# A change to a kernel

A Trainium2 kernel in raw Bass. Each change is traced through the code before it is run; then its result is given, and at the end why.

## The inputs

From the reference program:

~~~python
D_MODEL = 1024
BATCH = 1
SEQ = 256
DEPTH = 2
DEC_BATCH = 8
DEC_SEQ = 4
PAST_LEN = 1024
PAGE_SIZE = 128
HEAD_DIM = 64
MIX_W = D_MODEL
N_HEADS = MIX_W // HEAD_DIM
GLA_HEADS = N_HEADS // 4
GM_HEADS = N_HEADS // 4
SB_HEADS = N_HEADS - GLA_HEADS - GM_HEADS
GLA_W = GLA_HEADS * HEAD_DIM
GM_W = GM_HEADS * HEAD_DIM
SB_W = SB_HEADS * HEAD_DIM
GLA_LOWRANK = 16
GLA_TAU = 16.0
GLA_CHUNK = 64
GM_CHUNK = 128
SB_BLOCK = 128
SB_BIAS_INIT = -6.0
D_FF = ((8 * D_MODEL // 3 + 127) // 128) * 128
N_COND = 9
MACARON_W = 0.5
EPS = 1e-6
IN_COLS = 4 * GLA_W + GLA_LOWRANK + 2 * GM_W + 3 * SB_W
kernel_name = "hymba_gla_gmlp_stickbreak_macaron_decode"
_drawn_inputs = setup_inputs
def setup_inputs(seed: int = 0) -> dict:
    key = jax.random.key(seed)
    ks = jax.random.split(key, 26)
    f32 = jnp.float32
    nrm = lambda k, shape, s: jax.random.normal(k, shape, f32) * s
    n_pages = PAST_LEN // PAGE_SIZE
    n_used = DEC_BATCH * n_pages
    n_pool = n_used + max(1, n_used // 4)
    perm = jax.random.permutation(ks[0], n_pool)
    page_table = perm[:n_used].reshape(DEC_BATCH, n_pages).astype(jnp.int32)
    return {
        "x_prompt": nrm(ks[1], (BATCH, SEQ, D_MODEL), 1.0),
        "x_sample": nrm(ks[2], (DEC_BATCH, DEC_SEQ, D_MODEL), 1.0),
        "c_prompt": nrm(ks[3], (BATCH, D_MODEL), 1.0),
        "c_sample": nrm(ks[4], (DEC_BATCH, D_MODEL), 1.0),
        "cache_sb_k": nrm(ks[5], (DEPTH, n_pool, PAGE_SIZE, SB_HEADS, HEAD_DIM), 1.0),
        "cache_sb_v": nrm(ks[6], (DEPTH, n_pool, PAGE_SIZE, SB_HEADS, HEAD_DIM), 1.0),
        "state_gla": nrm(ks[7], (DEPTH, DEC_BATCH, GLA_HEADS, HEAD_DIM, HEAD_DIM), 1.0),
        "page_table": page_table,
        "cond_w": nrm(ks[8], (DEPTH, D_MODEL, N_COND * D_MODEL), 0.5 * D_MODEL ** -0.5),
        "cond_b": nrm(ks[9], (DEPTH, N_COND * D_MODEL), 0.02),
        "norm_pre": 1.0 + nrm(ks[10], (DEPTH, 3, D_MODEL), 0.05),
        "norm_post": 1.0 + nrm(ks[11], (DEPTH, 3, D_MODEL), 0.05),
        "ffn_w_in": nrm(ks[12], (DEPTH, 2, D_MODEL, 2 * D_FF), D_MODEL ** -0.5),
        "ffn_w_out": nrm(ks[13], (DEPTH, 2, D_FF, D_MODEL), D_FF ** -0.5),
        "mix_w_in": nrm(ks[14], (DEPTH, D_MODEL, IN_COLS), D_MODEL ** -0.5),
        "mix_w_out": nrm(ks[15], (DEPTH, MIX_W, D_MODEL), MIX_W ** -0.5),
        "gla_w_gate2": nrm(ks[16], (DEPTH, GLA_LOWRANK, GLA_W), GLA_LOWRANK ** -0.5),
        "gla_b_gate": nrm(ks[17], (DEPTH, GLA_W), 0.1),
        "gla_norm": 1.0 + nrm(ks[18], (DEPTH, GLA_W), 0.05),
        "gm_ln_w": 1.0 + nrm(ks[19], (DEPTH, GM_W), 0.05),
        "gm_ln_b": nrm(ks[20], (DEPTH, GM_W), 0.02),
        "gm_ws": nrm(ks[21], (DEPTH, GM_HEADS, GM_CHUNK, GM_CHUNK), GM_CHUNK ** -0.5),
        "gm_bs": 1.0 + nrm(ks[22], (DEPTH, GM_HEADS, GM_CHUNK), 0.1),
        "sb_bias": SB_BIAS_INIT + nrm(ks[23], (DEPTH, SB_HEADS), 0.5),
    }
def setup_inputs(seed=0):
    import zlib
    import numpy as np
    out = dict(_drawn_inputs(seed))
    spreads = {}
    factors = {'gla_norm': 17.945,
     'gm_ln_b': 2.938,
     'sb_bias': 38.304,
     'cache_sb_k': 8.0,
     'cache_sb_v': 8.0,
     'gm_bs': 4.346}
    for name, (base, spread) in spreads.items():
        noise = np.random.default_rng([zlib.crc32(name.encode()), seed]).standard_normal(out[name].shape)
        drawn = base * np.exp(spread * noise) if base else spread * noise
        out[name] = __import__('jax').numpy.asarray(drawn.astype(out[name].dtype))
    for name, factor in factors.items():
        out[name] = (out[name] * factor).astype(out[name].dtype)
    return out
~~~

## The kernel

This version passes the check below. Parts that the changes do not touch are left out, as marked.

~~~python
from contextlib import ExitStack
import numpy as np
import concourse.bass as bass
from concourse import mybir
F32 = mybir.dt.float32
F32R = mybir.dt.float32r
I32 = mybir.dt.int32
ALU = mybir.AluOpType
ACT = mybir.ActivationFunctionType
ds = bass.ds
P = 128
# ... lines 12 to 18 stand in the diff
    def at(self, layer, k):
        return layer * self.per_layer + (self.start + k)
def decoder_step(nc, x_prompt, x_sample, c_prompt, c_sample, cache_sb_k, cache_sb_v, state_gla,
# ... lines 22 to 25 left out
    L, NPOOL, PAGE, SBH, HD = cache_sb_k.shape
    D = x_prompt.shape[2]
    NP = x_prompt.shape[1]
    B, TS = x_sample.shape[:2]
# ... lines 30 to 35 stand in the diff
    NPG = page_table.shape[1]
    GH = state_gla.shape[2]
    GW = GH * HD
# ... lines 39 to 43 left out
    PT_ = NP // P
    PR = SBH // 2
    GP = GH // 2
# ... lines 47 to 53 stand in the diff
    N_IN, N_OUT, N_MI, N_MO = FB, 2 * KB, NF // 2, KB // 2
    POS_IN = [0, N_IN + N_OUT + N_MI + N_MO]
    POS_OUT = [N_IN, POS_IN[1] + N_IN]
    POS_MI = N_IN + N_OUT
    POS_MO = POS_MI + N_MI
    NW = POS_OUT[1] + N_OUT
    NCH = 3 * D // 256
# ... lines 61 to 65 left out
    YB_OUT = [0, KB + 2 + N_MO + 2]
    YB_MO = KB + 2
    ctx = ExitStack()
    with ctx:
        sems = []
        def signal(name, per_layer=1, start=0):
            s = Signal(ctx.enter_context(nc.semaphore(name)), per_layer, start)
            sems.append(s)
            return s
        BASE = 16512
        TOP = 229344
        at = [BASE]
        def tile(name, shape, dt=F32, offset=None):
            words = int(np.prod(shape[1:]))
            here = at[0] if offset is None else offset
            t = nc.alloc_sbuf_tensor_at(name, shape, dt, offset=here)
            if offset is None:
                at[0] += -(-words * 4 // 32) * 32
            assert here + words * 4 <= TOP, (name, here, words)
            return t
        raw = tile("raw", [P, 2, 2048])
        w_hi = tile("w_hi", [P, 2, 2048], F32R)
        w_lo = tile("w_lo", [P, 2, 2048], F32R)
        direct = tile("direct", [P, 4, 2048])
        X = tile("X", [P, KB, T])
        y_region = at[0]
        Y = tile("Y", [P, KB, T])
        a_region = at[0]
        a_hi = tile("a_hi", [P, KB, T], F32R)
        a_lo = tile("a_lo", [P, KB, T], F32R)
        a_end = at[0]
        M = tile("M", [P, 3, NF, NC])
        cT = tile("cT", [P, KB, 32])
# ... lines 99 to 106 stand in the diff
        suffix = tile("suffix", [P, P])
        causal = tile("causal", [P, P])
# ... lines 109 to 115 left out
        pages = tile("pages", [1, B * NPG], I32)
# ... lines 117 to 123 left out
        eps = tile("eps", [P, 1])
# ... lines 125 to 132 left out
        xsq = tile("xsq", [P, KB, T], F32, shared)
# ... lines 134 to 136 left out
        at[0] = shared
# ... lines 138 to 141 left out
        gt = [tile(f"gt{i}", [P, GP, T]) for i in range(4)]
# ... lines 143 to 147 left out
        S = tile("S", [P, 2, GP, P])
# ... lines 149 to 154 left out
        at[0] = g0
# ... lines 156 to 162 left out
        at[0] = a_region
# ... lines 164 to 167 left out
        dm = tile("dm", [P, GP, T])
# ... lines 169 to 177 left out
        PS = ctx.enter_context(nc.psum_tensor("PS", [P, 8, 512], F32))
# ... lines 179 to 181 left out
        lo_done = signal("lo_done", 2 * NW, 4)
        w_used = signal("w_used", NW, 2)
# ... lines 184 to 195 left out
        mod_ready = signal("mod_ready", 3, 1)
        gu_free = signal("gu_free", 2 * (N_IN + 2))
        silu_done = signal("silu_done", 2 * N_IN)
        h_ready = signal("h_ready", 2 * N_IN)
# ... lines 200 to 212 stand in the diff
        lrw_ready = signal("lrw_ready")
        pool_past = signal("pool_past", 7)
# ... lines 215 to 232 left out
        gm_std = signal("gm_std")
# ... lines 234 to 258 left out
        o_std = signal("o_std")
# ... lines 260 to 295 left out
        def _(sp):
            def weights(l, pos, j, slot, parts):
                sp.wait_ge(lo_done.sem, lo_done.at(l, 2 * pos - 2) + 2 * j)
                for h, src in enumerate(parts):
# ... lines 300 to 308 stand in the diff
                weights(l, POS_OUT[n], q, slot, [
                    ffn_w_out[l, n, r * P:(r + k) * P, ds(m * P, P)].rearrange("(k p) c -> p k c", p=P)
# ... lines 311 to 314 left out
            def room(l, dp, c):
                sp.wait_ge(direct_used.sem, direct_used.at(l, dp - 3) + c)
            def cond_load(lc, i, c, slot):
                for k in range(4):
                    r0 = (slot % 2) * (D // 2) + k * P
                    src = cond_w[lc, r0:r0 + P, ds(i * 3 * D + c * 1024 + (slot // 2) * 512, 512)]
                    sp.dma_start(direct[:, slot, 512 * k:512 * k + 512], src).then_inc(direct_in[slot].sem, 16)
            def cond(lc, l, i, c, slot):
                room(l, DP_C[i], c * 4 + slot)
                cond_load(lc, i, c, slot)
# ... lines 325 to 345 stand in the diff
                            ffn_out(l, n, i * 2 + s // 2, s % 2, s % 2, i * 4 + s)
                            cond(*conds_out, i, s)
                    with sp.Fori(NCH // 4, N_OUT // 4) as i:
                        for s in range(4):
                            ffn_out(l, n, i * 2 + s // 2, s % 2, s % 2, i * 4 + s)
                else:
                    with sp.Fori(0, N_OUT // 4) as i:
                        for s in range(4):
                            ffn_out(l, n, i * 2 + s // 2, s % 2, s % 2, i * 4 + s)
            sp.dma_start(pages[:, :], page_table.rearrange("b n -> (b n)").unsqueeze(0)).then_inc(rows_in.sem, 16)
            sp.dma_start(ctok[0:1, :], c_prompt).then_inc(rows_in.sem, 16)
            sp.dma_start(ctok[1:NC, :], c_sample).then_inc(rows_in.sem, 16)
            for layer in range(L):
                for r, n, src in ((V_CB, 72, cond_b[layer].rearrange("(r p) -> r p", p=P)),
# ... lines 360 to 364 left out
                                  (V_LB, 2, gm_ln_b[layer].rearrange("(r p) -> r p", p=P))):
                    sp.dma_start(vrow[r:r + n, layer, :], src).then_inc(rows_in.sem, 16)
# ... lines 367 to 372 stand in the diff
                    cond_load(0, 0, i, s)
            sp.wait_ge(rows_in.sem, ROWS * 16)
            with sp.Fori(0, L) as l:
# ... lines 376 to 383 left out
                    mix(l, mix_w_out, POS_MO, s, s, s * 256)
                page_loop(l, cache_sb_k, DP_K)
# ... lines 386 to 392 stand in the diff
            sp.dma_start(y_sample.rearrange("b t d -> (b t) d"), xtok[0:NS, 2, :]).then_inc(y_out.sem, 16)
            sp.wait_ge(y_out.sem, 48)
        @block.tensor
        def _(pe):
            def products(out, slot, word, src_hi, src_lo, k0, n, begins, ends):
                for i in range(n):
                    at_ = word + i * P
                    whi, wlo = w_hi[:, slot, at_:at_ + P], w_lo[:, slot, at_:at_ + P]
                    hi, lo = src_hi[:, k0 + i, :], src_lo[:, k0 + i, :]
                    pe.matmul(out, whi, hi, start=begins and i == 0, stop=False)
                    pe.matmul(out, whi, lo, start=False, stop=False)
                    last = pe.matmul(out, wlo, hi, start=False, stop=ends and i == n - 1)
                return last
            cond_sums = PS[:, 6:8, :].rearrange("p a b -> p (a b)")
            def cond_chunk(l, x, dp, c, slot):
                k = direct_in[slot]
                pair, half = divmod(slot, 2)
# ... lines 410 to 413 left out
                if half == 0:
                    if l is None:
                        pe.wait_ge(cond_copied.sem, c * 2 + pair + 1)
                    else:
                        pe.wait_ge(cond_copied.sem, cond_copied.at(l, 6 * x - 1 + pair) + c * 2)
# ... lines 419 to 424 left out
                last.then_inc(direct_used.sem, 1)
            def cond_turn():
# ... lines 427 to 432 stand in the diff
                for h in range(2):
                    pe.wait_ge(lo_done.sem, lo_done.at(l, 2 * pos + h + 1) + 2 * j)
                    if h == 0:
                        pe.wait_ge(gu_free.sem, gu_free.at(l, n * (N_IN + 2) + 1) + j)
                    last = products(PS[:, 2 * h + par, 0:T], par, 1024 * h, a_hi, a_lo, 0, KB, True, True)
                last.then_inc(w_used.sem, 1)
            def out_chunk(l, n, q, s):
                pos = POS_OUT[n]
                par, part, bank = s % 2, s % 2, (s // 2) % 2
                for h, (k, cnt) in enumerate(((0, 6), (6, 5))):
                    pe.wait_ge(lo_done.sem, lo_done.at(l, 2 * pos + h + 1) + 2 * q)
                    last = products(PS[:, bank, 0:T], par, 1024 * h, h_hi, h_lo, 11 * part + k, cnt,
                                    part == 0 and h == 0, part == 1 and h == 1)
                last.then_inc(w_used.sem, 1)
            def ffn(l, n, cond_in, cond_out):
# ... lines 448 to 455 stand in the diff
                with pe.Fori(NCH // 2, NCH // 2 + 3) as i:
# ... lines 457 to 463 left out
                yb = YB_OUT[n]
# ... lines 465 to 495 left out
                group(NG - 1, False, turn=bool(cond_out))
# ... lines 497 to 503 stand in the diff
                return (slice(i * P, i * P + P), P) if i < PT_ else (slice(NP, T), NS)
# ... lines 505 to 520 left out
            for g in range(SG):
                last = pe.matmul(PS[:, 2, g * NS:g * NS + NS],
                                 row_query[:, g, :, :, :, :].rearrange("k a b c d -> k (a b c d)"),
# ... lines 524 to 530 stand in the diff
                for s in range(4):
# ... lines 532 to 534 left out
            with pe.Fori(0, L) as l:
                ffn(l, 0, (0, DP_C[1]), (1, DP_C[2]))
                seam_squares(l, 0)
# ... lines 538 to 549 stand in the diff
                    pe.matmul(PS[:, 7, 0:T], lrw_hi[:, k, :], a_hi[:, k, :], start=k == 0, stop=False)
                    pe.matmul(PS[:, 7, 0:T], lrw_hi[:, k, :], a_lo[:, k, :], start=False, stop=False)
                    last = pe.matmul(PS[:, 7, 0:T], lrw_lo[:, k, :], a_hi[:, k, :], start=False, stop=k == KB - 1)
                last.then_inc(lr_sum.sem, 1)
                pe.wait_ge(mix_evac.sem, mix_evac.at(l, N_MI + 2))
# ... lines 555 to 579 left out
                with pe.Fori(0, SG) as i:
# ... lines 581 to 589 left out
                    def score(n):
                        pe.wait_ge(kt_ready.sem, kt_ready.at(l, n + 1) + 4 * NPG * i)
                        smp, page = divmod(n, NPG)
# ... lines 593 to 717 left out
                for g in range(2):
# ... lines 719 to 724 left out
                    for p in range(2):
                        top = snf[:, 512 * p:512 * p + 512]
                        low = snf[:, 1024 + 256 * p:1024 + 256 * p + 256]
                        pe.matmul(PS[:, p, :], suffix[:, :], top, start=True, stop=False)
                        pe.matmul(PS[:, p, :].rearrange("p (h q) -> p h q", h=2)[:, :, P:NP], ones[:, :],
                                  low, start=False, stop=True)
# ... lines 731 to 745 left out
                with pe.Fori(0, SG) as i:
# ... lines 747 to 752 left out
                    for smp in range(4):
                        for q in range(2):
                            slot = (2 * smp + q) % 4
                            k = direct_in[slot]
                            pe.wait_ge(k.sem, k.at(l, DP_V // 4 + 1 + smp // 2) * 64 + 128 * i)
                            for t in range(4):
                                page = 4 * q + t
# ... lines 760 to 803 left out
        def _(act):
            def split(l, pos, i, s, kind="in"):
                for h, (at_, n) in enumerate(halves(kind)):
                    k = raw_in[s][h]
                    act.wait_ge(k.sem, k.at(l, pos // 2 + 1) * 16 + i * 16)
                    if h == 0:
                        act.wait_ge(w_used.sem, w_used.at(l, pos + s - 1) + 2 * i)
                    act.activation(w_hi[:, s, at_:at_ + n], raw[:, s, at_:at_ + n], ACT.Copy)\
                        .then_inc(hi_done.sem, 1)
            def ffn(l, n, after):
                pos, out = POS_IN[n], POS_OUT[n]
                def silu(j, s):
                    act.wait_ge(w_used.sem, w_used.at(l, pos + 1) + j)
                    act.wait_ge(gu_free.sem, gu_free.at(l, n * (N_IN + 2) + 1) + j)
                    act.activation(sg[:, s, :], PS[:, s, 0:T], ACT.Silu).then_inc(silu_done.sem, 1)
                with act.Fori(0, N_IN // 2 - 1) as i:
                    for s in range(2):
                        split(l, pos, i + 1, s)
                        silu(i * 2 + s, s)
                for s in range(2):
                    split(l, out, 0, s, "out")
# ... lines 825 to 830 stand in the diff
                                   PS[:, s:s + 1, 0:T], ACT.Copy)
                    act.activation(ysq[:, s, :], PS[:, s, 0:T], ACT.Square).then_inc(yb_free.sem, 1)
                with act.Fori(0, KB // 2 - 1) as i:
                    for g in range(2):
                        for s in range(2):
                            split(l, out, 2 * i + 1 + g, s, "out")
                        evac(2 * i + g, g)
# ... lines 838 to 864 stand in the diff
            act.activation(cT[:, :, 0:NC], PS[:, 0, 0:KB * NC].rearrange("p (k c) -> p k c", c=NC), ACT.Copy)
# ... lines 866 to 876 stand in the diff
                act.wait_ge(zeroed.sem, zeroed.at(l, 1))
                act.activation(lrw_hi[:, :, 0:LR], lr_raw[:, :, :], ACT.Copy).then_inc(lrw_round.sem, 1)
                act.sem_inc(mix_evac.sem, 2)
                def mix_read(j, s):
                    act.wait_ge(w_used.sem, w_used.at(l, POS_MI + 1) + j)
                    out = Fm[:, 2 * j:2 * j + 2, :] if isinstance(j, int) else Fm[:, ds(2 * j, 2), :]
                    act.activation(out, PS[:, 2 * s:2 * s + 2, 0:T], ACT.Copy).then_inc(mix_evac.sem, 1)
# ... lines 884 to 891 left out
                act.activation(lr[:, :], PS[0:LR, 7, 0:T], ACT.Copy).then_inc(lr_ready.sem, 1)
                for i in range(3):
                    n = P if i < PT_ else NS
# ... lines 895 to 903 stand in the diff
                act.activation(gt[1][:, :, :], gt[1][:, :, :], ACT.Ln, bias=1.0).then_inc(gate_l.sem, 1)
# ... lines 905 to 907 left out
                act.activation(gt[1][:, :, :], gt[2][:, :, :], ACT.Exp, scale=1.0 / TAU).then_inc(gate_e.sem, 1)
# ... lines 909 to 912 left out
                act.activation(row_bias[:, :], PS[:, 6, 0:1], ACT.Copy).then_inc(bias_got.sem, 1)
                act.drain()
                act.wait_ge(zeroed.sem, zeroed.at(l, 2))
                with act.Fori(0, SG) as i:
# ... lines 917 to 920 left out
                    for n in range(4 * NPG):
                        act.wait_ge(kt_t.sem, kt_t.at(l, n + 1) + 4 * NPG * i)
# ... lines 923 to 925 left out
                    act.activation(z[:, ds(i, 1), 0:NOLD], PS[:, 0:2, :].rearrange("p a b -> p (a b)").unsqueeze(1),
                                   ACT.Identity, scale=HD ** -0.5, bias=row_bias[:, :])
                    act.activation(z[:, ds(i, 1), NOLD:], PS[:, 2:3, 0:NS], ACT.Identity,
# ... lines 929 to 937 stand in the diff
                        act.activation(a, a, ACT.Exp)
                    act.drain()
# ... lines 940 to 944 left out
                for p in range(PR):
                    act.wait_ge(zp_sum.sem, zp_sum.at(l, p + 1))
                    for h in range(2):
                        b_ = sbb[:, 2 * p + h:2 * p + h + 1]
                        act.activation(zp0[:, 2 * p + h, :], PS[:, 6, NP * h:NP * h + NP], ACT.Identity,
                                       scale=HD ** -0.5, bias=b_)
                        last = act.activation(zp1[:, 2 * p + h, :], PS[:, 7, P * h:P * h + P], ACT.Identity,
                                              scale=HD ** -0.5, bias=b_)
# ... lines 953 to 963 left out
                with act.Fori(0, SG) as i:
# ... lines 965 to 972 left out
                    for h in range(2):
                        r = slice(64 * h, 64 * h + 64)
                        for smp in range(4):
                            o = PS[r, 5, smp * P:smp * P + P].rearrange("d (p c) -> d p c", p=PR)
                            at_ = 8 * smp + TS * h
                            act.activation(Y[r, 4:8, ds(i * 4 * TS + (NP + TS * smp), TS)], o[:, :, at_:at_ + TS],
                                           ACT.Copy)
                act.drain()
                act.wait_ge(gla_done.sem, gla_done.at(l, 1))
                act.wait_ge(op_evac.sem, op_evac.at(l, PR))
                act.activation(a_hi[:, :, :], Y[:, :, :], ACT.Copy).then_inc(heads_round.sem, 1)
                act.sem_inc(yb_free.sem, 2)
# ... lines 985 to 999 stand in the diff
                n = P if i < PT_ else NS
# ... lines 1001 to 1004 left out
        def _(dve):
            tt, ts_, stt, cp = dve.tensor_tensor, dve.tensor_scalar, dve.scalar_tensor_tensor, dve.tensor_copy
            def split(l, pos, i, s, kind="in"):
                for h, (at_, n) in enumerate(halves(kind)):
                    dve.wait_ge(hi_done.sem, hi_done.at(l, 2 * (pos + s) + h + 1) + 4 * i)
                    tt(w_lo[:, s, at_:at_ + n], raw[:, s, at_:at_ + n], w_hi[:, s, at_:at_ + n],
                       ALU.subtract).then_inc(lo_done.sem, 1)
# ... lines 1012 to 1014 left out
            def modulation(i, v):
# ... lines 1016 to 1020 left out
                dve.drain()
                stt(m[:, KB:2 * KB, :], m[:, KB:2 * KB, :], 1.0, col(V_PRE + KB * i, KB), ALU.add, ALU.mult)
                stt(m[:, 2 * KB:, :], m[:, 2 * KB:, :], 1.0 if i == 1 else 0.5, col(V_POST + KB * i, KB),
                    ALU.mult, ALU.mult).then_inc(mod_ready.sem, 1)
            def sample(t, k0=0, k1=KB):
                return t[:, k0:k1, NP:T].rearrange("p k (b t) -> p k b t", t=TS)
            def per_sample(i, k0):
# ... lines 1028 to 1064 stand in the diff
                def hidden(j, s):
                    dve.wait_ge(silu_done.sem, silu_done.at(l, n * N_IN + 1) + j)
                    at_ = slice(j, j + 1) if isinstance(j, int) else ds(j, 1)
                    tt(hf[:, s:s + 1, :], sg[:, s:s + 1, :], PS[:, 2 + s:3 + s, 0:T], ALU.mult)\
                        .then_inc(gu_free.sem, 1)
                    dve.drain()
                    cp(h_hi[:, at_, :], hf[:, s:s + 1, :])
                    dve.drain()
                    tt(h_lo[:, at_, :], hf[:, s:s + 1, :], h_hi[:, at_, :], ALU.subtract)\
                        .then_inc(h_ready.sem, 1)
                i_in = 1 if n == 0 else 0
                with dve.Fori(0, NCH // 4) as i:
                    for s in range(4):
                        split(l, pos, i * 2 + (s // 2 + 1), s % 2)
                        hidden(i * 4 + s, s % 2)
                        if s >= 2:
                            copy_sums(direct_used.at(l, DP_C[i_in]), i, s - 2)
                with dve.Fori(NCH // 2, N_IN // 2 - 1) as i:
                    for s in range(2):
                        split(l, pos, i + 1, s)
                        hidden(i * 2 + s, s)
                for s in range(2):
                    split(l, out, 0, s, "out")
                    hidden(N_IN - 2 + s, s)
                dve.wait_ge(cond_t.sem, cond_t.at(l, 1 if n == 0 else 3))
                modulation(i_in, (lambda a, k: vec[:, a:a + k]) if n == 0 else (lambda a, k: vecs[:, L - 1, a:a + k]))
                with dve.Fori(0, KB // 2 - 1) as i:
                    for g in range(2):
                        for s in range(2):
                            split(l, out, 2 * i + 1 + g, s, "out")
                        if n == 0:
# ... lines 1096 to 1104 stand in the diff
            dve.sem_inc(lo_done.sem, 4)
            dve.sem_inc(w_used.sem, 2)
# ... lines 1107 to 1109 left out
            for i in range(3):
                n = P if i < PT_ else NS
                for g in range(2):
                    src = PS[:, 2 + 2 * i + g, :].rearrange("p (k t) -> p k t", k=4)
                    last = cp(X[:, 4 * g:4 * g + 4, P * i:P * i + n], src[:, :, 0:n])
            last.then_inc(start_copied.sem, 1)
# ... lines 1116 to 1132 stand in the diff
                    .then_inc(lrw_ready.sem, 1)
                with dve.Fori(0, N_MI // 2 - 1) as i:
# ... lines 1135 to 1138 left out
                dve.wait_ge(mix_evac.sem, mix_evac.at(l, N_MI + 2))
# ... lines 1140 to 1157 left out
                dve.drain()
                ts_(gt[2][:, :, :], gt[0][:, :, :], 0.0, None, ALU.min)
                dve.drain()
                stt(gt[1][:, :, :], gt[2][:, :, :], 2.0, gt[0][:, :, :], ALU.mult, ALU.subtract)\
                    .then_inc(gate_n.sem, 1)
# ... lines 1163 to 1171 stand in the diff
                               vec[:, V_LB + j:V_LB + j + 1], ALU.mult, ALU.add)
                last.then_inc(vn_f.sem, 1)
                dve.wait_ge(gate_l.sem, gate_l.at(l, 1))
                tt(gt[0][:, :, :], gt[2][:, :, :], gt[1][:, :, :], ALU.subtract)
                dve.drain()
# ... lines 1177 to 1179 left out
                dve.drain()
# ... lines 1181 to 1271 left out
                for j in range(GP):
# ... lines 1273 to 1277 left out
                    dve.drain()
# ... lines 1279 to 1283 left out
                    last.then_inc(s0_new.sem, 1)
                    if j == 0:
# ... lines 1286 to 1293 stand in the diff
                    last = stt(Y[:, j, :], gt[0][:, j, :], vec[:, V_GN + j:V_GN + j + 1], Fm[:, GG + j, :],
                               ALU.mult, ALU.mult)
                last.then_inc(gla_done.sem, 1)
                dve.drain()
                dve.wait_ge(z_free.sem, z_free.at(l, SG + 1))
                tt(z[:, :, NOLD:], z[:, :, NOLD:], new_mask[:, :, :], ALU.add)
                dve.drain()
                ts_(sm[:, :, :], z[:, :, :], TOP_Z, None, ALU.min).then_inc(sp_n.sem, 1)
# ... lines 1302 to 1322 left out
                for g in range(2):
# ... lines 1324 to 1331 left out
                    tt(z1.rearrange("p h q -> p (h q)"), z1.rearrange("p h q -> p (h q)"),
                       PS[:, 2, :], ALU.subtract).then_inc(c_sub.sem, 1)
# ... lines 1334 to 1339 left out
                dve.drain()
                dve.wait_ge(heads_round.sem, heads_round.at(l, 1))
# ... lines 1342 to 1354 stand in the diff
                pool.drain()
                return pool.affine_select(out=t, in_=src, compare_op=op, fill=fill, base=base,
# ... lines 1357 to 1398 left out
            def after(sig, l, k):
# ... lines 1400 to 1453 left out
def kernel(**inputs):
# ... lines 1455 to 1457 left out
    depth, _, _, sb_heads, hd = a["cache_sb_k"].shape
    batch, seq, d = a["x_prompt"].shape
    dec, dseq, _ = a["x_sample"].shape
# ... lines 1461 to 1473 left out
~~~

## The check

Each version is built for the chip and then run in the instruction-level simulator with its race detector on. The run must end, and the outputs must be finite and agree with the reference within bounds. A version can fail by a data race, a semaphore race, a deadlock, NaN or inf, wrong values, a read of memory that it has not written, or a refusal by the build. The simulator fills memory that was never written with NaN and refuses most reads of bytes that still belong to an earlier tile.

## Change 1, to the kernel above

~~~diff
--- before.py
+++ after.py
@@ -12,7 +12,7 @@
 EPS = 1e-6
 MASKED = -1e30
 TOP_Z = 30.0
-SOFTPLUS_TABLES = "natural_log_exp_and_others"
+LOG_TABLES = "natural_log_exp_and_others"
 class Signal:
     def __init__(self, sem, per_layer, start=0):
         self.sem, self.per_layer, self.start = sem, per_layer, start
@@ -30,6 +30,7 @@
     NS = B * TS
     T = NP + NS
     KB = D // P
+    KP = KB // 2
     FF = ffn_w_out.shape[2]
     FB = FF // P
     NC = 1 + B
@@ -47,7 +48,7 @@
     SG = B // 4
     NOLD = NPG * PAGE
     NKEY = NOLD + NS
-    assert (D, NP, NS, FB, NPG, PAGE, PR, GP, PT_) == (1024, 256, 32, 22, 8, 128, 4, 2, 2)
+    assert (L, D, NP, NS, FB, NPG, PAGE, PR, GP, PT_) == (2, 1024, 256, 32, 22, 8, 128, 4, 2, 2)
     GQ, GK, GV, GG, MU, MV, SK, SQ, SV = 0, 2, 4, 6, 8, 10, 12, 16, 20
     NF = 24
     LRC = 4 * GW
@@ -99,8 +100,7 @@
         vecs = tile("vecs", [P, L, P])
         vec = tile("vec", [P, P])
         V_CB, V_PRE, V_POST, V_GB, V_GN, V_LW, V_LB = 0, 72, 96, 120, 122, 124, 126
-        std = tile("std", [P, T])
-        rstd = tile("rstd", [P, T])
+        rstd = tile("rstd", [P, 2, T])
         ident = tile("ident", [P, P])
         ones = tile("ones", [P, P])
         head_ones = tile("head_ones", [P, P])
@@ -200,13 +200,14 @@
         yb_free = signal("yb_free", 2 * (KB + 2) + (N_MO + 2))
         ssy_done = signal("ssy_done", 3)
         std_y = signal("std_y", 3)
-        x_upd = signal("x_upd", 3 * KB)
-        x_sq = signal("x_sq", 3 * KB, KB)
+        x_upd = signal("x_upd", 3 * KP)
+        x_sq = signal("x_sq", 3 * KP, KP)
+        x_scaled = signal("x_scaled", 3, 1)
         ssx_done = signal("ssx_done", 3, 1)
         std_x = signal("std_x", 3)
-        a_f32 = signal("a_f32", 3 * KB)
-        a_round = signal("a_round", 3 * KB)
-        a_ready = signal("a_ready", 3 * KB)
+        a_f32 = signal("a_f32", 3 * KP)
+        a_round = signal("a_round", 3 * KP)
+        a_ready = signal("a_ready", 3 * KP)
         mix_evac = signal("mix_evac", N_MI + 2)
         zeroed = signal("zeroed", 2)
         lrw_round = signal("lrw_round")
@@ -300,9 +301,10 @@
                     n = src.shape[1] * src.shape[2]
                     dst = raw[:, slot, 1024 * h:1024 * h + n].rearrange("p (k c) -> p k c", c=P)
                     sp.dma_start(dst, src).then_inc(raw_in[slot][h].sem, 16)
-            def ffn_in(l, n, j, slot):
-                cols = [ffn_w_in[l, n, :, ds(j * P + h * FF, P)] if not isinstance(j, int)
-                        else ffn_w_in[l, n, :, j * P + h * FF:j * P + h * FF + P] for h in (0, 1)]
+            def ffn_in(l, n, j, slot, source=None):
+                source = l if source is None else source
+                cols = [ffn_w_in[source, n, :, ds(j * P + h * FF, P)] if not isinstance(j, int)
+                        else ffn_w_in[source, n, :, j * P + h * FF:j * P + h * FF + P] for h in (0, 1)]
                 weights(l, POS_IN[n], j, slot, [c.rearrange("(k p) c -> p k c", p=P) for c in cols])
             def ffn_out(l, n, m, part, slot, q):
                 rows = [(11 * part, 6), (11 * part + 6, 5)]
@@ -325,21 +327,23 @@
             def page_loop(l, cache, dp):
                 with sp.Fori(0, NPC // 4) as i:
                     for q in range(4):
+                        _, found = nc.values_load_multi_w_load_instructions(
+                            pages[0:1, ds(i * 16 + 4 * q, 4)], engines=[sp.engine], min_val=0,
+                            max_val=NPOOL - 1,
+                            skip_runtime_bounds_check_because="the table holds the pool's page numbers")
                         room(l, dp, i * 4 + q)
-                        for t in range(4):
-                            page = sp.value_load(pages[0:1, ds(i * 16 + 4 * q + t, 1)], min_val=0,
-                                                 max_val=NPOOL - 1)
+                        for t, page in enumerate(found):
                             src = cache[l, ds(page, 1), :, :, :].rearrange("o s h d -> s (o h d)")
                             sp.dma_start(direct[:, q, 512 * t:512 * t + 512], src)\
                                 .then_inc(direct_in[q].sem, 16)
             def ffn(l, n, conds_in, conds_out):
                 with sp.Fori(0, NCH // 4) as i:
                     for s in range(4):
-                        ffn_in(l, n, i * 4 + s, s % 2)
+                        ffn_in(l, n, i * 4 + (s + 2), s % 2)
                         cond(*conds_in, i, s)
-                with sp.Fori(0, (N_IN - NCH) // 2) as i:
+                with sp.Fori(NCH // 2 + 1, N_IN // 2) as i:
                     for s in range(2):
-                        ffn_in(l, n, i * 2 + s + NCH, s)
+                        ffn_in(l, n, i * 2 + s, s)
                 if conds_out:
                     with sp.Fori(0, NCH // 4) as i:
                         for s in range(4):
@@ -367,6 +371,8 @@
             for i in range(PT_):
                 sp.dma_start(xtok[:, i, :], x_prompt[0, i * P:i * P + P, :]).then_inc(rows_in.sem, 16)
             sp.dma_start(xtok[0:NS, 2, :], x_sample.rearrange("b t d -> (b t) d")).then_inc(rows_in.sem, 16)
+            for s in range(2):
+                ffn_in(0, 0, s, s)
             with sp.Fori(0, NCH // 4) as i:
                 for s in range(4):
                     sp.wait_ge(direct_used.sem, i * 4 + s + 1)
@@ -386,7 +392,11 @@
                 page_loop(l, cache_sb_v, DP_V)
                 for s in range(2):
                     mix(l, mix_w_out, POS_MO, 2 + s, s, (2 + s) * 256)
+                for s in range(2):
+                    ffn_in(l, 1, s, s)
                 ffn(l, 1, (L - 1, l, 0), None)
+                for s in range(2):
+                    ffn_in(l + 1, 0, s, s, source=L - 1)
             sp.wait_ge(out_copied.sem, 1)
             for i in range(PT_):
                 sp.dma_start(y_prompt[0, i * P:i * P + P, :], xtok[:, i, :]).then_inc(y_out.sem, 16)
@@ -427,6 +437,24 @@
                 for q in range(NCH // 2):
                     last = pe.transpose(cond_sums[:, q * P:q * P + P], crow[:, q * P:q * P + P], ident[:, :])
                 last.then_inc(cond_t.sem, 1)
+            def paired_products(s, banks, pair_ready):
+                for k in range(KB):
+                    if k % 2 == 0:
+                        pair_ready(k // 2)
+                    for h in range(2):
+                        at_ = 1024 * h + k * P
+                        whi, wlo = w_hi[:, s, at_:at_ + P], w_lo[:, s, at_:at_ + P]
+                        out = PS[:, banks[h], 0:T]
+                        pe.matmul(out, whi, a_hi[:, k, :], start=k == 0, stop=False)
+                        pe.matmul(out, whi, a_lo[:, k, :], start=False, stop=False)
+                        last = pe.matmul(out, wlo, a_hi[:, k, :], start=False, stop=k == KB - 1)
+                return last
+            def first_step(l, n, i):
+                pos = POS_IN[n]
+                pe.wait_ge(lo_done.sem, lo_done.at(l, 2 * pos + 2) + 8 * i)
+                pe.wait_ge(gu_free.sem, gu_free.at(l, n * (N_IN + 2) + 1) + 4 * i)
+                paired_products(0, (0, 2), lambda k: pe.wait_ge(a_ready.sem, a_ready.at(l, 2 * n * KP + k + 1)))\
+                    .then_inc(w_used.sem, 1)
             def in_step(l, n, j, s):
                 pos = POS_IN[n]
                 par = s % 2
@@ -448,8 +476,9 @@
                 with pe.Fori(0, NCH // 4) as i:
                     for s in range(4):
                         if s == 0:
-                            pe.wait_ge(a_ready.sem, a_ready.at(l, (2 * n + 1) * KB))
-                        in_step(l, n, i * 4 + s, s)
+                            first_step(l, n, i)
+                        else:
+                            in_step(l, n, i * 4 + s, s)
                         if s == 0:
                             pe.wait_ge(mod_ready.sem, mod_ready.at(l, cond_in[0]))
                         cond_chunk(l, *cond_in, i, s)
@@ -497,7 +526,8 @@
                 squares(2 * NG - 1, 1, ends=True).then_inc(ssy_done.sem, 1)
             def seam_squares(l, seam):
                 for k in range(KB):
-                    pe.wait_ge(x_sq.sem, x_sq.at(l, seam * KB + k + 1))
+                    if k % 2 == 0:
+                        pe.wait_ge(x_sq.sem, x_sq.at(l, seam * KP + k // 2 + 1))
                     last = pe.matmul(PS[:, 4, 0:T], ones[:, :], xsq[:, k, :], start=k == 0, stop=k == KB - 1)
                 last.then_inc(ssx_done.sem, 1)
             def token_tile(i):
@@ -524,7 +554,7 @@
                                  neg_mask_s[:, :], start=True, stop=True)
             last.then_inc(row_set.sem, 1)
             for k in range(KB):
-                pe.wait_ge(x_sq.sem, k + 1)
+                pe.wait_ge(x_sq.sem, k // 2 + 1)
                 last = pe.matmul(PS[:, 4, 0:T], ones[:, :], xsq[:, k, :], start=k == 0, stop=k == KB - 1)
             last.then_inc(ssx_done.sem, 1)
             with pe.Fori(0, NCH // 4) as i:
@@ -538,12 +568,16 @@
                 with pe.Fori(0, N_MI // 2) as i:
                     for s in range(2):
                         if s == 0:
-                            pe.wait_ge(a_ready.sem, a_ready.at(l, 2 * KB))
-                        for h in range(2):
-                            pe.wait_ge(lo_done.sem, lo_done.at(l, 2 * POS_MI + h + 1 + 2 * s) + 4 * i)
-                            if h == 0:
-                                pe.wait_ge(mix_evac.sem, mix_evac.at(l, s + 1) + 2 * i)
-                            last = products(PS[:, 2 * s + h, 0:T], s, 1024 * h, a_hi, a_lo, 0, KB, True, True)
+                            pe.wait_ge(lo_done.sem, lo_done.at(l, 2 * POS_MI + 2) + 4 * i)
+                            pe.wait_ge(mix_evac.sem, mix_evac.at(l, 1) + 2 * i)
+                            last = paired_products(0, (0, 1), lambda k: pe.wait_ge(
+                                a_ready.sem, a_ready.at(l, KP + k + 1)))
+                        else:
+                            for h in range(2):
+                                pe.wait_ge(lo_done.sem, lo_done.at(l, 2 * POS_MI + h + 3) + 4 * i)
+                                if h == 0:
+                                    pe.wait_ge(mix_evac.sem, mix_evac.at(l, 2) + 2 * i)
+                                last = products(PS[:, 2 + h, 0:T], 1, 1024 * h, a_hi, a_lo, 0, KB, True, True)
                         last.then_inc(w_used.sem, 1)
                 pe.wait_ge(lrw_ready.sem, lrw_ready.at(l, 1))
                 for k in range(KB):
@@ -825,6 +859,7 @@
                     silu(N_IN - 2 + s, s)
                 act.drain()
                 act.sem_inc(yb_free.sem, 2)
+                act.preload_act_table_set(LOG_TABLES)
                 def evac(m, s):
                     act.wait_ge(w_used.sem, w_used.at(l, out + 2) + 2 * m)
                     act.activation(Y[:, ds(m, 1), :] if not isinstance(m, int) else Y[:, m:m + 1, :],
@@ -838,27 +873,35 @@
                 for s in range(2):
                     split(l, out, KB - 1, s, "out")
                 evac(KB - 2, 0)
-                if after is not None:
-                    for s in range(2):
-                        split(l, after, 0, s)
+                split(*after, 0, 0)
                 evac(KB - 1, 1)
+                split(*after, 0, 1)
+            def rsqrt(out, mean, scale):
+                act.activation(out, mean, ACT.Ln, scale=scale, bias=eps[:, :])
+                act.drain()
+                return act.activation(out, out, ACT.Exp, scale=-0.5)
+            def scale_prompt(p, pair):
+                for kb in (2 * pair, 2 * pair + 1):
+                    last = act.activation(Y[:, kb, 0:NP], X[:, kb, 0:NP], ACT.Copy, scale=M[:, p, KB + kb, 0:1])
+                return last
             def seam_post(l, k):
                 act.wait_ge(ssy_done.sem, ssy_done.at(l, k + 1))
-                act.activation(std[:, :], PS[:, 5, 0:T], ACT.Sqrt, scale=1.0 / D, bias=eps[:, :])\
-                    .then_inc(std_y.sem, 1)
-                for kb in range(KB):
-                    act.wait_ge(x_upd.sem, x_upd.at(l, k * KB + kb + 1))
-                    act.activation(xsq[:, kb, :], X[:, kb, :], ACT.Square).then_inc(x_sq.sem, 1)
+                rsqrt(rstd[:, 0, :], PS[:, 5, 0:T], 1.0 / D).then_inc(std_y.sem, 1)
+                for j in range(KP):
+                    act.wait_ge(x_upd.sem, x_upd.at(l, k * KP + j + 1))
+                    act.activation(xsq[:, 2 * j:2 * j + 2, :], X[:, 2 * j:2 * j + 2, :], ACT.Square)\
+                        .then_inc(x_sq.sem, 1)
+                    last = scale_prompt((k + 1) % 3, j)
+                last.then_inc(x_scaled.sem, 1)
             def pre(l, p):
                 act.wait_ge(ssx_done.sem, ssx_done.at(l, p))
-                act.activation(std[:, :], PS[:, 4, 0:T], ACT.Sqrt, scale=1.0 / D, bias=eps[:, :])\
-                    .then_inc(std_x.sem, 1)
-                if p == 0:
-                    for s in range(2):
-                        split(l, POS_IN[0], 0, s)
-                for kb in range(KB):
-                    act.wait_ge(a_f32.sem, a_f32.at(l, p * KB + kb + 1))
-                    act.activation(a_hi[:, kb, :], Y[:, kb, :], ACT.Copy).then_inc(a_round.sem, 1)
+                rsqrt(rstd[:, 1, :], PS[:, 4, 0:T], 1.0 / D).then_inc(std_x.sem, 1)
+                for j in range(KP):
+                    act.wait_ge(a_f32.sem, a_f32.at(l, p * KP + j + 1))
+                    for kb in (2 * j, 2 * j + 1):
+                        act.activation(a_hi[:, kb, 0:NP], Y[:, kb, 0:NP], ACT.Identity, bias=M[:, p, kb, 0:1])
+                    act.activation(a_hi[:, 2 * j:2 * j + 2, NP:T], Y[:, 2 * j:2 * j + 2, NP:T], ACT.Copy)\
+                        .then_inc(a_round.sem, 1)
             act.wait_ge(rows_in.sem, ROWS * 16)
             act.activation(ctok[:, :], ctok[:, :], ACT.Silu).then_inc(c_silu.sem, 1)
             act.wait_ge(tposed.sem, 1)
@@ -866,11 +909,19 @@
             act.activation(vecs[:, :, :], PS[:, 1, 0:L * P].rearrange("p (k c) -> p k c", c=P), ACT.Copy)\
                 .then_inc(c_copied.sem, 1)
             act.wait_ge(start_copied.sem, 1)
-            for kb in range(KB):
-                act.activation(xsq[:, kb, :], X[:, kb, :], ACT.Square).then_inc(x_sq.sem, 1)
+            for j in range(KP):
+                act.activation(xsq[:, 2 * j:2 * j + 2, :], X[:, 2 * j:2 * j + 2, :], ACT.Square)\
+                    .then_inc(x_sq.sem, 1)
+            act.preload_act_table_set(LOG_TABLES)
+            for s in range(2):
+                split(0, POS_IN[0], 0, s)
+            act.wait_ge(mod_ready.sem, 1)
+            for j in range(KP):
+                last = scale_prompt(0, j)
+            last.then_inc(x_scaled.sem, 1)
             with act.Fori(0, L) as l:
                 pre(l, 0)
-                ffn(l, 0, POS_MI)
+                ffn(l, 0, (l, POS_MI))
                 seam_post(l, 0)
                 pre(l, 1)
                 act.wait_ge(small_in.sem, small_in.at(l, 1) * 64)
@@ -895,9 +946,8 @@
                     act.wait_ge(kv_t.sem, kv_t.at(l, 2 * i + 1))
                     act.activation(kst[0:n, i, :], PS[0:n, 2, :], ACT.Copy).then_inc(kv_k.sem, 1)
                 act.wait_ge(var_sum.sem, var_sum.at(l, 1))
-                act.activation(std[:, :], PS[:, 6, 0:T], ACT.Sqrt, scale=1.0 / GW, bias=eps[:, :])\
-                    .then_inc(gm_std.sem, 1)
-                act.preload_act_table_set(SOFTPLUS_TABLES)
+                act.preload_act_table_set(LOG_TABLES)
+                rsqrt(rstd[:, 0, :], PS[:, 6, 0:T], 1.0 / GW).then_inc(gm_std.sem, 1)
                 act.wait_ge(gate_n.sem, gate_n.at(l, 1))
                 act.activation(gt[1][:, :, :], gt[1][:, :, :], ACT.Exp)
                 act.drain()
@@ -929,9 +979,8 @@
                                    scale=HD ** -0.5, bias=row_bias[:, :]).then_inc(z_free.sem, 1)
                 act.activation(Fm[:, GG:GG + 2, :], Fm[:, GG:GG + 2, :], ACT.Silu).then_inc(g_silu.sem, 1)
                 act.wait_ge(oss_sum.sem, oss_sum.at(l, 1))
-                act.activation(gt[2][:, :, :], PS[:, 6:8, 0:T], ACT.Sqrt, scale=1.0 / HD, bias=eps[:, :])\
-                    .then_inc(o_std.sem, 1)
-                act.preload_act_table_set(SOFTPLUS_TABLES)
+                act.preload_act_table_set(LOG_TABLES)
+                rsqrt(gt[2][:, :, :], PS[:, 6:8, 0:T], 1.0 / HD).then_inc(o_std.sem, 1)
                 def log1p_exp(k, parts):
                     act.wait_ge(sp_n.sem, sp_n.at(l, k))
                     for a in parts:
@@ -985,15 +1034,16 @@
                 for j in range(N_MO):
                     if j < 2:
                         split(l, POS_MO, 1, j % 2)
-                    else:
-                        split(l, POS_IN[1], 0, j % 2)
+                    elif j == 2:
+                        split(l, POS_IN[1], 0, 0)
                     act.wait_ge(w_used.sem, w_used.at(l, POS_MO + j + 1))
                     act.activation(Y[:, 2 * j:2 * j + 2, :], PS[:, 2 * (j % 2):2 * (j % 2) + 2, 0:T], ACT.Copy)
                     act.activation(ysq[:, 2 * (j % 2):2 * (j % 2) + 2, :], PS[:, 2 * (j % 2):2 * (j % 2) + 2, 0:T],
                                    ACT.Square).then_inc(yb_free.sem, 1)
+                split(l, POS_IN[1], 0, 1)
                 seam_post(l, 1)
                 pre(l, 2)
-                ffn(l, 1, None)
+                ffn(l, 1, (l + 1, POS_IN[0]))
                 seam_post(l, 2)
             act.wait_ge(out_t.sem, 1)
             for i in range(3):
@@ -1028,37 +1078,45 @@
                 return M[:, i, k0:k0 + KB, 1:NC].unsqueeze(3).to_broadcast([P, KB, B, TS])
             def over_blocks(row, n=KB):
                 return row.unsqueeze(1).to_broadcast([P, n, T])
-            def seam_post(l, k):
+            def gate_prompt(k, kb0, kb1):
+                for kb in range(kb0, kb1):
+                    ts_(Y[:, kb, 0:NP], Y[:, kb, 0:NP], M[:, k, 2 * KB + kb, 0:1], None, ALU.mult)
+            def scale_samples(p):
+                tt(sample(Y), sample(X), per_sample(p, KB), ALU.mult)
+            def seam_post(l, k, yb, gated, after):
+                dve.wait_ge(yb_free.sem, yb_free.at(l, yb))
+                gate_prompt(k, gated, KB)
+                tt(sample(Y), sample(Y), per_sample(k, 2 * KB), ALU.mult)
+                dve.drain()
                 dve.wait_ge(std_y.sem, std_y.at(l, k + 1))
-                dve.reciprocal(rstd[:, :], std[:, :])
-                dve.drain()
-                tt(Y[:, :, :], Y[:, :, :], over_blocks(rstd[:, :]), ALU.mult)
-                dve.drain()
-                tt(sample(Y), sample(Y), per_sample(k, 2 * KB), ALU.mult)
-                dve.drain()
-                tt(sample(X), sample(X), sample(Y), ALU.add)
-                for kb in range(KB):
-                    stt(X[:, kb, 0:NP], Y[:, kb, 0:NP], M[:, k, 2 * KB + kb, 0:1], X[:, kb, 0:NP],
-                        ALU.mult, ALU.add).then_inc(x_upd.sem, 1)
+                for j in range(KP):
+                    y, x = Y[:, 2 * j:2 * j + 2, :], X[:, 2 * j:2 * j + 2, :]
+                    tt(y, y, over_blocks(rstd[:, 0, :], 2), ALU.mult)
+                    dve.drain()
+                    tt(x, x, y, ALU.add).then_inc(x_upd.sem, 1)
+                dve.drain()
+                scale_samples((k + 1) % 3)
+                split(*after, 0, 1)
             def pre(l, p):
+                dve.wait_ge(x_scaled.sem, x_scaled.at(l, p))
                 dve.wait_ge(std_x.sem, std_x.at(l, p + 1))
-                dve.reciprocal(rstd[:, :], std[:, :])
-                dve.drain()
-                tt(Y[:, :, :], X[:, :, :], over_blocks(rstd[:, :]), ALU.mult)
-                dve.drain()
-                tt(sample(Y), sample(Y), per_sample(p, KB), ALU.mult)
-                dve.drain()
-                tt(sample(Y), sample(Y), per_sample(p, 0), ALU.add)
-                for kb in range(KB):
-                    ts_(Y[:, kb, 0:NP], Y[:, kb, 0:NP], M[:, p, KB + kb, 0:1], M[:, p, kb, 0:1],
-                        ALU.mult, ALU.add).then_inc(a_f32.sem, 1)
-                dve.drain()
-                if p == 0:
-                    for s in range(2):
-                        split(l, POS_IN[0], 0, s)
-                for kb in range(KB):
-                    dve.wait_ge(a_round.sem, a_round.at(l, p * KB + kb + 1))
-                    tt(a_lo[:, kb, :], Y[:, kb, :], a_hi[:, kb, :], ALU.subtract).then_inc(a_ready.sem, 1)
+                def low(j):
+                    dve.wait_ge(a_round.sem, a_round.at(l, p * KP + j + 1))
+                    for kb in (2 * j, 2 * j + 1):
+                        stt(a_lo[:, kb, 0:NP], Y[:, kb, 0:NP], M[:, p, kb, 0:1], a_hi[:, kb, 0:NP],
+                            ALU.add, ALU.subtract)
+                    tt(a_lo[:, 2 * j:2 * j + 2, NP:T], Y[:, 2 * j:2 * j + 2, NP:T],
+                       a_hi[:, 2 * j:2 * j + 2, NP:T], ALU.subtract).then_inc(a_ready.sem, 1)
+                for j in range(KP):
+                    y = Y[:, 2 * j:2 * j + 2, :]
+                    tt(y, y, over_blocks(rstd[:, 1, :], 2), ALU.mult)
+                    dve.drain()
+                    tt(sample(Y, 2 * j, 2 * j + 2), sample(Y, 2 * j, 2 * j + 2),
+                       M[:, p, 2 * j:2 * j + 2, 1:NC].unsqueeze(3).to_broadcast([P, 2, B, TS]), ALU.add)\
+                        .then_inc(a_f32.sem, 1)
+                    if j:
+                        low(j - 1)
+                low(KP - 1)
             def ffn(l, n, after):
                 pos, out = POS_IN[n], POS_OUT[n]
                 dve.sem_inc(gu_free.sem, 2)
@@ -1096,9 +1154,9 @@
                             copy_sums(direct_used.at(l, DP_C[2]), i, g)
                 for s in range(2):
                     split(l, out, KB - 1, s, "out")
-                if after is not None:
-                    for s in range(2):
-                        split(l, after, 0, s)
+                dve.wait_ge(yb_free.sem, yb_free.at(l, YB_OUT[n] + 2 + KB - 2))
+                gate_prompt(2 * n, 0, KB - 2)
+                split(*after, 0, 0)
                 if n == 0:
                     dve.wait_ge(cond_t.sem, cond_t.at(l, 2))
                     modulation(2, lambda a, k: vec[:, a:a + k])
@@ -1116,17 +1174,21 @@
             dve.wait_ge(row_set.sem, 1)
             cp(new_mask[:, :, :], PS[:, 2, 0:SG * NS].rearrange("p (g s) -> p g s", g=SG)).then_inc(row_got.sem, 1)
             dve.wait_ge(c_copied.sem, 1)
+            for s in range(2):
+                split(0, POS_IN[0], 0, s)
             with dve.Fori(0, NCH // 4) as i:
                 for pair in range(2):
                     copy_sums(4, i, pair)
             dve.wait_ge(cond_t.sem, 1)
             modulation(0, lambda a, k: vecs[:, 0, a:a + k])
+            dve.drain()
+            scale_samples(0)
             with dve.Fori(0, L) as l:
                 dve.drain()
                 cp(vec[:, :].unsqueeze(1), vecs[:, ds(l, 1), :])
                 pre(l, 0)
-                ffn(l, 0, POS_MI)
-                seam_post(l, 0)
+                ffn(l, 0, (l, POS_MI))
+                seam_post(l, 0, YB_OUT[0] + 2 + KB, KB - 2, (l, POS_MI))
                 pre(l, 1)
                 dve.wait_ge(lrw_round.sem, lrw_round.at(l, 1))
                 tt(lrw_lo[:, :, 0:LR], lr_raw[:, :, :], lrw_hi[:, :, 0:LR], ALU.subtract)\
@@ -1163,9 +1225,7 @@
                 values(1)
                 values(2)
                 dve.wait_ge(gm_std.sem, gm_std.at(l, 1))
-                dve.reciprocal(rstd[:, :], std[:, :])
-                dve.drain()
-                tt(dm[:, :, :], dm[:, :, :], over_blocks(rstd[:, :], GP), ALU.mult)
+                tt(dm[:, :, :], dm[:, :, :], over_blocks(rstd[:, 0, :], GP), ALU.mult)
                 dve.drain()
                 for j in range(GP):
                     last = ts_(dm[:, j, :], dm[:, j, :], vec[:, V_LW + j:V_LW + j + 1],
@@ -1286,8 +1346,6 @@
                         spread(1)
                 dve.wait_ge(o_std.sem, o_std.at(l, 1))
                 dve.wait_ge(g_silu.sem, g_silu.at(l, 1))
-                dve.reciprocal(gt[2][:, :, :], gt[2][:, :, :])
-                dve.drain()
                 tt(gt[0][:, :, :], gt[0][:, :, :], gt[2][:, :, :], ALU.mult)
                 dve.drain()
                 for j in range(GP):
@@ -1342,13 +1400,12 @@
                 tt(a_lo[:, :, :], Y[:, :, :], a_hi[:, :, :], ALU.subtract).then_inc(heads_ready.sem, 1)
                 for s in range(2):
                     split(l, POS_MO, 1, s)
-                for s in range(2):
-                    split(l, POS_IN[1], 0, s)
-                seam_post(l, 1)
+                split(l, POS_IN[1], 0, 0)
+                seam_post(l, 1, YB_MO + 2 + N_MO, 0, (l, POS_IN[1]))
                 pre(l, 2)
                 dve.wait_ge(outs_done.sem, outs_done.at(l, 1))
-                ffn(l, 1, None)
-                seam_post(l, 2)
+                ffn(l, 1, (l + 1, POS_IN[0]))
+                seam_post(l, 2, YB_OUT[1] + 2 + KB, KB - 2, (l + 1, POS_IN[0]))
         @block.gpsimd
         def _(pool):
             def select(t, src, pattern, op, base, cm, fill):
~~~

### Trace

1. The hunks in order.
- `SOFTPLUS_TABLES` is renamed `LOG_TABLES`; `KP = 4` is added; L is asserted to be 2.
- `std` and `rstd` `[P, T]` become one `rstd [P, 2, T]`, the same bytes.
- `x_upd`, `x_sq`, `a_f32`, `a_round`, `a_ready` count pairs of blocks; `x_scaled` (3 per layer, start 1) is new.
- SP: chunks 0 and 1 of each FFN input are loaded early, the second FFN also prefetching for `l + 1`; page numbers are loaded four at a time.
- PE: `paired_products`, `first_step`, pair waits in the squares.
- ACT: `rsqrt` by Ln and Exp, `scale_prompt` into Y, `pre` with a bias, splits moved.
- DVE: gating moved forward, `scale_samples`, new `seam_post` and `pre`, reciprocals removed, splits moved.

2. SP chunk counts. The first loop gives j = 2..13 (i = 0..2, `i * 4 + (s + 2)`), the second `Fori(7, 11)` gives 14..21. With 0 and 1 loaded ahead, that is 22. Slots are j % 2 throughout. The prologue waits are lo_done >= 4 - 2 + 2j = 2 and 4, met by `dve.sem_inc(lo_done.sem, 4)`. For l = 1 the prefetch uses `source=L - 1`, so no address leaves the tensor.

3. Positions: POS_OUT[0] = 22, POS_MI = 38, POS_MO = 50, POS_IN[1] = 54, POS_OUT[1] = 76, NW = 92. A split for `(l + 1, 0)` with s = 0 waits w_used >= 92(l+1) + 1, which is 2 + 91 chunks of layer l, so chunk 90 is used; s = 1 needs chunk 91. Both are the same slot's last use. In the mix, `j == 2` asks 55, the value that evacuation j = 2 also asks; the s = 1 split asks 56 after j = 3. No cycle shows here.

4. PE waits. `first_step` at i = 0, 1, 2 asks lo_done for both halves of chunks 0, 4, 8 (`+ 8 * i`) and gu_free `+ 4 * i`; banks 0 and 2 match `2 * h + par` with par 0. a_ready offsets are 0, KP and 2KP for p = 0, 1, 2, with four increments each. The mix uses banks 0, 1 then 2, 3 as before. Each bank's group has its own start at k = 0, so interleaving two banks clears nothing of the other.

5. Can the early gate touch Y before ACT writes it? yb_free reaches 2 + 6 = 8 once blocks 0..5 are evacuated, and `gate_prompt(2 * n, 0, KB - 2)` touches just those. ACT then writes blocks 6 and 7, which are disjoint. The seams ask 10, 16 and 26, each the count after the last evacuation. ysq comes from PSUM, so gating Y leaves the mean square alone. M rows are 0 for n = 0 and 2 for n = 1, which are the seams' own.

6. `seam_post` on DVE: Y is gated, `dve.drain()`, then per pair `tt(y, y, ...)`, drain, `tt(x, x, y)` with x_upd. ACT overwrites the prompt part of the same Y pair only after that increment, so the DVE read has ended. The sample columns stay with DVE. x_scaled: the prologue gives 1 = at(0, 0), seam k gives 3l + 2 + k = at(l, k + 1). M[:, 0] for the next layer is ready before seam 2, since DVE's modulation and drains precede x_upd.

7. rstd slots: in `pre` and `seam_post`, ACT writes slot 1 after ssx_done, slot 0 after ssy_done; DVE's reads of slot 0 in `seam_post` end before the last x_upd, which ACT awaits. `rsqrt` drains between Ln and Exp. Copy with a per-partition scale and Identity with a per-partition bias are affine operands that ScalarE takes. `stt(Y + M - a_hi)` forms the same fp32 sum that ACT rounded.

8. What follows `scale_samples` on DVE? At seams 0 and 1 the order is: last `tt(x, x, y)`, `dve.drain()`, `tt(sample(Y), sample(X), ...)`, two split halves, waits on x_scaled and std_x, then `tt(y, y, over_blocks(rstd[:, 1, :], 2), ALU.mult)` for j = 0. That reads sample columns 256..287 of Y blocks 0 and 1, just written by `scale_samples`. The removed code had a drain after the reciprocal in `pre`; the new `pre` has its first drain only after this tt.

9. Does a semaphore close it? `scale_samples` has no increment. std_x derives from ssx_done, x_sq and x_upd, and the last x_upd comes before `scale_samples`. x_scaled derives from x_upd too. The split halves wait on hi_done from ACT and raise lo_done, which DVE does not await here. So nothing orders that write's completion against the read. The Trainium skill (VectorE page) says that a read after write on this engine is not safe by itself; it also reports that one intervening op removed the stale read in its measurement. Two split ops stand between, so the value may be right, but that is an observation and not an order a detector need accept. For j >= 1 the drain inside trip 0 covers the read.

10. Is seam 2 alike? Its next `pre(l, 0)` follows the loop's opening `dve.drain()`, and so does the first `pre(l, 0)` after the prologue's `scale_samples(0)`. Only `pre(l, 1)` and `pre(l, 2)` are exposed.

11. At the end, the last seam still writes dead values into Y. ACT later fills xtok after out_t, with no printed order against DVE's `scale_samples`. Whether xtok lies on `y_region` is in left-out lines, so this stays open. The removed reciprocal drains before `dm` and `gt[0]` also rest on left-out lines.

12. Deadlock: chunk 57's load waits for the lo of chunk 55, done at the end of DVE's seam; that seam needs only ACT and PE work that precedes it. No wait circle appears.

13. Weighing: counts, banks and arithmetic agree. The finding is the undrained DVE read of Y's sample columns at `pre(l, 1)`, met first in layer 0 on any schedule. The forecast is a data race; the doubt is whether the intervening split operations count as an order.

Verdict before the run: it fails with a data race (chance of passing: 36 in 100).

### Result

The version failed with a data race.

~~~text
RaceCondition: Single-core race (core 0)
READ(Y_54) without proper synchronization with prior op WRITE(Y_54) which is DVE instruction #218, but this READ is only synchronized with DVE instructions through #217.
Prior Instruction I-7664 : DVE TensorTensor out=[dt.float32@Y_54_set+256:[[2304, 128], [288, 8], [1, 32]]] in=[dt.float32@X_53_set+256:[[2304, 128], [288, 8], [1, 32]], dt.float32@M_57_set+289:[[648, 128], [9, 8], [1, 8], [0, 4]]] op=AluOpType.mult 
Current Instruction I-7675 : DVE TensorTensor wait:S[std_x]>=R[DVE_tmp_7517] out=[dt.float32@Y_54_set:[[2304, 128], [1, 576]]] in=[dt.float32@Y_54_set:[[2304, 128], [1, 576]], dt.float32@rstd_61_set+288:[[576, 128], [0, 2], [1, 288]]] op=AluOpType.mult 
~~~

## Trying a fix

Steps 8 and 9 found this fault. I-7664, DVE #218, is `scale_samples` writing `Y_54` from column 256 of each block; I-7675 is the j = 0 `tt(y, y, ...)` with `rstd` at +288, synchronized only through #217. A drain in `pre` serves every seam. Step 11's last write gets a wait, in case `xtok`, whose place is in left-out lines, overlaps Y.

~~~diff
--- before.py
+++ after.py
@@ -1046,4 +1046,5 @@
                 ffn(l, 1, (l + 1, POS_IN[0]))
                 seam_post(l, 2)
+            act.wait_ge(lo_done.sem, lo_done.at(L, 4))
             act.wait_ge(out_t.sem, 1)
             for i in range(3):
@@ -1100,4 +1101,5 @@
             def pre(l, p):
                 dve.wait_ge(x_scaled.sem, x_scaled.at(l, p))
+                dve.drain()
                 dve.wait_ge(std_x.sem, std_x.at(l, p + 1))
                 def low(j):
~~~

The drain stands between `scale_samples` and the first multiply at every seam, so the reported pair is ordered. The added ACT wait asks 2 * 184 + 8 = 376, the last `lo_done` count, raised by DVE after its final sample write; the ACT splits it needs come earlier, so no circle forms. The remaining risk is a hidden second fault, chiefly at the drains removed before `dm` and `gt[0]`, whose producers are left out. Chance of passing: 77 in 100.

The patched version passed the check.

The run confirms that the drain in `pre` cures the reported race; the patched version was not run on a chip. At `pre(l, 0)` it is not needed for the write by `scale_samples`, since the loop opens with a drain; there it only makes DVE wait also for the `cp` into `vec`, which `pre` does not read. The ACT wait guesses at the left-out place of `xtok`. Its need is not proven, and it gives up any overlap of the output copies with DVE's last splits. The rest of the change stays.

## Why change 1 failed

The rule comes from the message: a DVE read of bytes that an earlier DVE instruction wrote needs synchronization with that write, and queue order does not supply it. Before the change, `pre` wrote Y itself, with `dve.drain()` between dependent operations.

Harm on a chip is unclear: the Trainium skill's VectorE page measured that one intervening DVE operation removed the stale read. Two stand here, so correct values are likely; not run.

The trace in hindsight. The forecast of a data race was right, and steps 8 and 9, which decided it, hold.

The result settles step 9's doubt: the two split operations do not count as an order for the detector. The message shows only the `pre(l, 1)` case; the `pre(l, 2)` case of step 10 follows from the same code and is covered by the same drain.

Step 11's question about `xtok` stays open here, because its place is in left-out lines. The drains removed before `dm` and `gt[0]` stayed out, and the patched version passed the simulator, which settles nothing about a chip.

To carry over. Where an engine reads bytes that it wrote itself, as when a write is moved ahead of a phase that used to produce those bytes, check for a drain or a completion wait between the write and its first reader. Trace each wait to an increment on the write itself, on a later compute instruction of the same engine, or on work ordered after the write's completion; an increment on earlier work does not order it.
